# A change to a kernel

A Trainium2 kernel in raw Bass. Each change is traced through the code before it is run; then its result is given, and at the end why.

## The inputs

From the reference program:

~~~python
D_MODEL = 1024
BATCH = 1
SEQ = 256
DEPTH = 1
LRU_WIDTH = 1024
LRU_BLOCKS = 16
LRU_BLOCK_W = LRU_WIDTH // LRU_BLOCKS
CONV_WIDTH = 4
LRU_C = 8.0
HEAD_DIM = 64
N_Q_HEADS = 16
N_KV_HEADS = 4
Q_PER_KV = N_Q_HEADS // N_KV_HEADS
ATTN_WIDTH = N_Q_HEADS * HEAD_DIM
KV_WIDTH = N_KV_HEADS * HEAD_DIM
WINDOW = 128
BLOCK = 128
ROPE_THETA = 10000.0
D_FF = 2816
MACARON_SCALE = 0.5
NORM_EPS = 1e-6
MASK_VALUE = -1e30
IN_WIDTH = 2 * LRU_WIDTH + ATTN_WIDTH + 2 * KV_WIDTH + 2 * D_MODEL
IN_SPLITS = (
    LRU_WIDTH,
    2 * LRU_WIDTH,
    2 * LRU_WIDTH + ATTN_WIDTH,
    2 * LRU_WIDTH + ATTN_WIDTH + KV_WIDTH,
    2 * LRU_WIDTH + ATTN_WIDTH + 2 * KV_WIDTH,
    2 * LRU_WIDTH + ATTN_WIDTH + 2 * KV_WIDTH + D_MODEL,
)
DEPTH_2 = 2
CONV_WIDTH_2 = 512
CONV_GROUPS = 8
CONV_K = 3
MLA_HEADS = 8
MLA_Q_LORA = 256
MLA_KV_LORA = 128
MLA_NOPE = 64
MLA_ROPE = 32
MLA_V = 64
MLA_QK = MLA_NOPE + MLA_ROPE
DIL_PATTERNS = ((128, 1), (512, 4), (2048, 16))
DIL_HEADS = 8
def setup_inputs(seed=0):
    out = dict(first_inputs(seed))
    for name, value in second_inputs(seed + 1).items():
        if name != "x":
            out[name + "_2"] = value
    return out
def setup_inputs(seed=0):
    import zlib
    import numpy as np
    out = dict(_drawn_inputs(seed))
    spreads = {}
    factors = {'lru_b_a': 8.0,
     'lru_b_x': 8.0,
     'attn_sinks': 2.697,
     'ffn2_post_g': 3.133,
     'norm_g_2': 4.304,
     'b_gate_2': 4.319,
     'conv_b_2': 25.754,
     'q_a_norm_g_2': 8.0,
     'kv_a_norm_g_2': 8.0,
     'mla_q_norm_g_2': 8.0,
     'mla_k_norm_g_2': 8.0,
     'dil_q_norm_g_2': 30.447,
     'dil_k_norm_g_2': 30.14}
    for name, (base, spread) in spreads.items():
        noise = np.random.default_rng([zlib.crc32(name.encode()), seed]).standard_normal(out[name].shape)
        drawn = base * np.exp(spread * noise) if base else spread * noise
        out[name] = jnp.asarray(drawn.astype(out[name].dtype))
    for name, factor in factors.items():
        out[name] = (out[name] * factor).astype(out[name].dtype)
    return out
~~~

## The kernel

This version passes the check below. Parts that the changes do not touch are left out, as marked.

~~~python
import math
from contextlib import ExitStack
import concourse.bass as bass
import numpy as np
from concourse import mybir
F32 = mybir.dt.float32
F32R = mybir.dt.float32r
ALU = mybir.AluOpType
ACT = mybir.ActivationFunctionType
AX = mybir.AxisListType
P = 128
SEQ = 256
TOK = SEQ // P
D = 1024
KD = D // P
# ... lines 16 to 18 left out
LAYERS = 2
TILE = 1024
# ... lines 21 to 26 stand in the diff
HEAD = 64
HALF = HEAD // 2
Q_HEADS = 16
KV_HEADS = 4
LRU_C = 8.0
CONV1 = 4
MLA_HEADS = 8
NOPE = 64
ROPE2 = 32
QK = NOPE + ROPE2
DIL_HEADS = 8
DIL_GROUPS = 3
DILATIONS = (1, 4, 16)
DIL_BACK = 128
# ... lines 41 to 53 left out
LAYER_CHUNKS = 22
# ... lines 55 to 67 left out
        at, after = layer_at(layer), layer_at(layer + 1)
# ... lines 69 to 77 left out
        at, s = min(free)
# ... lines 79 to 87 left out
C_DIL = C_MASK2 + SEQ
# ... lines 89 to 94 left out
L_NORM, L_CONVW, L_CONVB, L_QA, L_KVA, L_DQ, L_DK, L_GQ = 0, 8, 20, 24, 26, 27, 30, 33
L_GK = L_GQ + ROPE2
L_GCOL = L_GK + ROPE2
# ... lines 98 to 101 left out
def At(base, layer=0, per=0):
    return base + layer * per
class Steps:
    def __init__(self, eng, sem):
        self.eng, self.sem, self.n = eng, sem, 0
    def mark(self, ins):
        ins.then_inc(self.sem, 1)
        self.n += 1
# ... lines 110 to 118 left out
def slope(g, h):
    return 2.0 ** (-8.0 * (g * DIL_HEADS + h + 1) / (DIL_GROUPS * DIL_HEADS))
def units_two_tiles(heads):
    return [(0, list(range(h, h + 8))) for h in range(0, heads, 8)] + [
# ... lines 123 to 148 stand in the diff
        squares = sb("squares", [P, 80])
        rstd = sb("rstd", [P, 80])
# ... lines 151 to 155 left out
        probs = sb("probs", [P, 1024])
        probs_t = sb("probs_t", [P, 1024])
# ... lines 158 to 170 stand in the diff
        bias_parts = sb("bias_parts", [BIAS_ROWS, 512], F32R)
        def view(at, *shape):
# ... lines 173 to 208 left out
        dil_v = view(256, DIL_GROUPS, TOK, 512)
        dil_q = view(3328, 4 * DIL_GROUPS, SEQ)
        dil_k = view(6400, 4 * DIL_GROUPS, SEQ)
# ... lines 212 to 216 left out
        mla_t = view(17664, 2 * MLA_HEADS, SEQ)
# ... lines 218 to 225 left out
        def slot(t):
            s = SLOT_OF[t]
            if s < BASE_SLOTS:
                return w_hi[:, s, :], w_lo[:, s, :]
            if s >= BASE_SLOTS + 4:
                return tail_hi[:, s - BASE_SLOTS - 4, :], tail_lo[:, s - BASE_SLOTS - 4, :]
            hi, lo, f = ((y2_hi, y2_lo, 4), (y2_hi, y2_lo, 0), (y1_hi, y1_lo, 4), (y1_hi, y1_lo, 0))[s - BASE_SLOTS]
            return [v[:, f:f + 4, :].rearrange("p f s -> p (f s)") for v in (hi, lo)]
        psum = ctx.enter_context(nc.psum_tensor("psum", [P, 8, 512], F32))
# ... lines 235 to 237 left out
            return base + 6 * i - 2 if i else base
        def hidden_count(f, i, toks):
# ... lines 240 to 245 stand in the diff
            return psum[:, b:8, :].rearrange("p b n -> p (b n)")[:, 0:n]
        raw_loaded = [sem(f"raw_loaded{i}") for i in range(RAW)]
# ... lines 248 to 251 left out
        lo_ready = sem("lo_ready")
        weights_used = sem("weights_used")
# ... lines 254 to 281 left out
        dve_freed = sem("dve_freed")
        scores_ready = sem("scores_ready")
        max_ready = sem("max_ready")
# ... lines 285 to 318 left out
        heads_turned = sem("heads_turned")
        heads_hi = sem("heads_hi")
        heads_lo = sem("heads_lo")
# ... lines 322 to 337 left out
        dil_copied = sem("dil_copied")
# ... lines 339 to 354 left out
        def freed(fill, layer=None):
# ... lines 356 to 431 left out
        def _(act):
# ... lines 433 to 439 left out
            def refill(done, most=2):
                nonlocal next_tile
                for _ in range(most):
                    if next_tile < ALL_TILES and FREE_AT[next_tile] <= done:
                        split_hi(next_tile)
                        next_tile += 1
            def pre_square(n, tok):
                if n == 0:
                    act.wait_ge(x_loaded[tok], 16)
                else:
                    act.wait_ge(x_ready, TOK * (n - 1) + tok + 1)
                act.activation(norm[:, tok, :], res[:, tok, :], ACT.Square,
                               accum_out=squares[:, tok:tok + 1]).then_inc(squares_ready, 1)
# ... lines 453 to 459 left out
            def x_copy(n, tok):
                for b in range(2):
                    act.wait_ge(norm_turned, 4 * n + 2 * tok + b + 1)
                    act.activation(x_hi[:, 4 * b:4 * b + 4, tok * P:(tok + 1) * P],
                                   psum[:, 4 + 2 * tok + b, :].rearrange("p (k s) -> p k s", s=P), ACT.Copy
                                   ).then_inc(norm_hi, 1)
            def load_pre(n):
                act.dma_start(pre_rows[n], gains[3 + n, :, :]).then_inc(pre_loaded[n], 16)
            def bank_copies(dst, f0, src, scale, done):
                for b in range(2):
                    act.activation(dst[:, f0 + 2 * b:f0 + 2 * b + 2, :].rearrange("p f s -> p (f s)"),
                                   src[:, 512 * b:512 * (b + 1)], ACT.Copy, scale=scale).then_inc(done, 1)
# ... lines 472 to 574 left out
            def probs_copy(u):
                act.wait_ge(probs_turned, u)
                act.activation(probs_t[:, 0:512], psum[:, 4, :], ACT.Copy).then_inc(probs_act, 1)
# ... lines 578 to 732 left out
            for l in range(LAYERS):
# ... lines 734 to 741 stand in the diff
                for q in range(1, 4):
# ... lines 743 to 750 stand in the diff
                    z = norm[:, (j + 1) % 2, :].rearrange("p (t n) -> p t n", t=TOK)
# ... lines 752 to 755 left out
                    act.activation(z, pair(fill_of(1 + j)), ACT.Copy).then_inc(act_freed, 1)
# ... lines 757 to 761 left out
                def dil_copy(j):
# ... lines 763 to 774 stand in the diff
                    if c > 1:
                        refill(t)
                    if c == 1:
                        act.wait_ge(bias_loaded, At(16, l, 16))
                        act.activation(bias_parts[:, :], bias_stage, ACT.Copy).then_inc(bias_split, 1)
                    if c == 3:
# ... lines 781 to 785 left out
                        act.activation(mla_v.rearrange("p t (h n) -> p (t h) n", n=HEAD), up[:, :, NOPE:P],
                                       ACT.Copy).then_inc(up_copied, 1)
# ... lines 788 to 813 left out
                    if c == 16:
                        act.activation(a_z, pair(fill_of(c - 1)).rearrange("p b (f s) -> p (b f) s", s=SEQ), ACT.Tanh,
                                       scale=0.5).then_inc(silu_tanh, 1)
                    if 17 <= c <= 22:
                        i = c - 17
                        act.activation(ga_t[:, i // 2, :, (i % 2) * 512:(i % 2 + 1) * 512], pair(fill_of(c - 1)),
                                       ACT.Tanh, scale=0.5).then_inc(act_freed, 1)
# ... lines 821 to 823 left out
                    if c == 2:
                        act.wait_ge(lora_turned, At(1, l, 1))
                        for k in range(3):
                            gain = lp[:, L_QA + k:L_QA + k + 1]
                            act.activation(y2_hi[:, 4 + k, :], wide(4, 1024)[:, k * SEQ:(k + 1) * SEQ], ACT.Copy,
# ... lines 829 to 835 stand in the diff
                        for r in range(2):
                            act.wait_ge(mla_turned, At(r + 1, l, 4))
                            act.activation(mla_t[0:QK, 4 * r:4 * r + 4, :].rearrange("p h s -> p (h s)"),
# ... lines 839 to 847 stand in the diff
                            act.activation(mla_t[0:QK, 4 * r:4 * r + 4, :].rearrange("p h s -> p (h s)"),
                                           wide((6, 4)[r % 2], 1024)[0:QK, :], ACT.Copy,
                                           scale=lp[0:QK, L_GCOL + r // 2:L_GCOL + r // 2 + 1]
                                           ).then_inc(mla_copied, 1)
                    if c == 2:
# ... lines 853 to 858 left out
                        for tok in range(TOK):
                            act.activation(qk[:, tok, 0:MLA_HEADS, :].rearrange("p h n -> p (h n)"),
                                           wide(2 * ((3 + tok) % 2), MLA_HEADS * QK), ACT.Copy).then_inc(act_freed, 1)
                        refill(t + 6)
                    if c == 14:
                        act.wait_ge(heads_turned, At(3, l, 2))
                        bank_copies(y1_hi, 4, wide(4, 1024), 0.5, heads_hi)
                    if c == 17:
                        act.wait_ge(ya_ready, At(1, l, 1))
                        act.activation(y1_hi[:, 0:4, :], a_z, ACT.Copy, scale=0.5).then_inc(ya_hi, 1)
                        if l + 1 < LAYERS:
# ... lines 870 to 877 stand in the diff
                act.wait_ge(merged_turned, At(3, l, 2))
                bank_copies(x_hi, 0, wide(4, 1024), 0.5, merged_hi)
# ... lines 880 to 884 left out
                if l + 1 < LAYERS:
# ... lines 886 to 893 stand in the diff
            act.wait_ge(layer_loaded, 16 * LAYERS)
        @block.vector
        def _(dve):
            step = Steps(dve, dve_step)
            next_tile = 0
            def split_lo(t):
                hi, lo = slot(t)
                dve.wait_ge(hi_ready, t + 1)
                dve.tensor_tensor(lo, raw[:, t % RAW, :], hi.bitcast(F32), ALU.subtract).then_inc(lo_ready, 1)
            def refill(done, most=2):
                nonlocal next_tile
                for _ in range(most):
                    if next_tile < ALL_TILES and FREE_AT[next_tile] <= done:
                        split_lo(next_tile)
                        next_tile += 1
            def rest(out_, in_, scale, hi):
                return dve.scalar_tensor_tensor(out_, in_, scale, hi.bitcast(F32), ALU.mult, ALU.subtract)
            def bank_rests(lo, hi, f0, src, scale, copied, n, done):
                for b in range(2):
                    fs = slice(f0 + 2 * b, f0 + 2 * b + 2)
                    dve.wait_ge(copied, (n + (b + 1)))
                    rest(lo[:, fs, :].rearrange("p f s -> p (f s)"), src[:, 512 * b:512 * (b + 1)], scale,
                         hi[:, fs, :].rearrange("p f s -> p (f s)")).then_inc(done, 1)
# ... lines 917 to 1024 left out
            def negated_max(n, width):
                return dve.tensor_reduce(scores_max[:, 0:n], rows(n, width), AX.X, ALU.max, negate=True)
            def probs_copy(u, blocks):
                dve.wait_ge(probs_turned, u)
                n = (blocks - 4) * P
                dve.tensor_copy(probs_t[:, 512:512 + n], psum[:, 5, 0:n]).then_inc(probs_dve, 1)
# ... lines 1031 to 1257 left out
            for l in range(LAYERS):
                base = At(LAYER_AT, l, LAYER_TILES)
                dve.wait_ge(layer_loaded, At(16, l, 16))
                step.mark(dve.tensor_scalar(lp[:, L_DQ:L_DQ + 3], lp[:, L_DQ:L_DQ + 3], HEAD ** -0.5, None, ALU.mult))
                step.mark(dve.tensor_scalar(lp[:, L_GCOL:L_GCOL + 1], lp[:, L_GCOL:L_GCOL + 1], QK ** -0.5, None, ALU.mult))
# ... lines 1263 to 1269 stand in the diff
                def z_of(n):
                    return norm[:, n, :].rearrange("p (t n) -> p t n", t=TOK)
                def dil_sum(j):
                    dve.wait_ge(dil_squares, At(j + 1, l, 6))
                    at = 8 + 16 * (j % 2)
                    dve.tensor_reduce(squares[:, at:at + 16], probs[:, :].rearrange("p (h n) -> p h n", n=HEAD), AX.X,
                                      ALU.add).then_inc(dil_sums, 1)
                def dil_norm(j):
                    at = 8 + 16 * (j % 2)
# ... lines 1279 to 1297 left out
                def last_values():
                    dve.wait_ge(values_ready, At(UB + UNITS_LAYER, l, UNITS_LAYER))
                    recip_sums(DIL_HEADS, 2 * DIL_HEADS)
                    divide_rows(y_tok[:, 1, :], psum[:, 7, :], DIL_HEADS, DIL_HEADS).then_inc(values_read, 1)
                    dve.wait_ge(values_read, At(6, l, 4))
                    dve.tensor_tensor(y_tok, y_tok, z_of(1), ALU.mult).then_inc(heads_ready, 1)
                def add_product(m, h):
                    part = slice(h * 512, (h + 1) * 512)
                    fill = fill_of(LAYER_CHUNKS) + 2 * m + h
                    if m == 0:
                        gated(merged2[:, :, part], ga_t[:, 0, :, part], fill).then_inc(dve_freed, 1)
                        return
                    gated(merge_tmp2, ga_t[:, m, :, part], fill).then_inc(dve_freed, 1)
                    dve.wait_ge(*freed(fill, l))
# ... lines 1312 to 1315 left out
                        step.link(ins)
                UB = len(UNITS1)
# ... lines 1318 to 1328 stand in the diff
                            mask_scores(un, qt, len(heads), mask_causal)
# ... lines 1330 to 1343 stand in the diff
                    if c == 14:
                        dve.wait_ge(weights_used, t)
# ... lines 1346 to 1350 left out
                    if c == 15:
                        conv2((2,))
                        dve.wait_ge(weights_used, t)
# ... lines 1354 to 1357 left out
                    if c == 16:
                        dve.wait_ge(silu_tanh, At(3, l, 3))
                        step.link(dve.scalar_tensor_tensor(
                            flat_rows(a_z), flat_rows(a_z), 1.0, pair(fill_of(15)).rearrange("p b n -> p (b n)"),
                            ALU.add, ALU.mult))
                        dve.sem_inc(dve_freed, 1)
# ... lines 1364 to 1369 stand in the diff
                        low = slice(BIAS_REST, BIAS_ROWS)
                        dve.tensor_tensor(bias_parts[low, :], bias_stage[low, :], bias_parts[low, :].bitcast(F32), ALU.subtract
# ... lines 1372 to 1383 left out
                    if c == 2:
                        dil_sum(0)
                        for k in range(3):
# ... lines 1387 to 1394 stand in the diff
                        divide_rows(y_tok[:, 1, :], psum[:, 7, :], MLA_HEADS, MLA_HEADS).then_inc(values_read, 1)
                        step.mark(dve.memset(conv_in[:, :, 0:CONV2 - 1], 0.0))
# ... lines 1397 to 1399 left out
                    if c == 2:
                        dil_norm(0)
# ... lines 1402 to 1415 stand in the diff
                        refill(t + 5)
                        refill(t + 6)
# ... lines 1418 to 1420 left out
                    if c == 4:
                        dve.tensor_reduce(squares[:, 56:72], qk_sq[:, 1, :, :], AX.X, ALU.add).then_inc(mla_sums, 1)
# ... lines 1423 to 1427 left out
                    if c == 6:
                        for n, at in enumerate((L_GQ, L_GK)):
                            part = qk[:, :, n * MLA_HEADS:(n + 1) * MLA_HEADS, NOPE:]
                            gain = lp[:, at:at + ROPE2].unsqueeze(1).unsqueeze(1)
# ... lines 1432 to 1434 left out
                    if c == 7:
                        half = ROPE2 // 2
                        c_, s_ = (rope2[:, j, :, :].unsqueeze(2).broadcast_to([P, TOK, 2 * MLA_HEADS, half])
# ... lines 1438 to 1442 left out
                    if c == 11:
                        dve.wait_ge(values_ready, At(UB + 1, l, UNITS_LAYER))
                        recip_sums(0, MLA_HEADS)
                        divide_rows(y_tok[:, 0, :], psum[:, 6, :], MLA_HEADS, 0).then_inc(values_read, 1)
# ... lines 1447 to 1449 left out
                    if c == 17:
                        dve.wait_ge(values_ready, At(UB + 7, l, UNITS_LAYER))
                        recip_sums(0, DIL_HEADS)
                        divide_rows(y_tok[:, 0, :], psum[:, 6, :], DIL_HEADS, 0).then_inc(values_read, 1)
# ... lines 1454 to 1460 stand in the diff
                dve.wait_ge(weights_used, t + 2)
                add_product(2, 0)
# ... lines 1463 to 1465 left out
                dve.wait_ge(weights_used, t + 4)
# ... lines 1467 to 1472 left out
                dve.tensor_tensor(res[:, 0, :], res[:, 0, :], wide(4, D), ALU.add).then_inc(x_ready, 1)
                if l + 1 < LAYERS:
                    refill(t + 5)
# ... lines 1476 to 1486 stand in the diff
                        dve.wait_ge(weights_used, t + (10, 12)[h])
                        dve.tensor_tensor(res[:, 1, part], res[:, 1, part], psum[:, 6 + h, :], ALU.add
# ... lines 1489 to 1491 left out
        def _(pe):
            def three(out_, lh, rh, start, stop, skip=False):
                (l_hi, l_lo), (r_hi, r_lo) = lh, rh
                for n, (a, b) in enumerate(((l_hi, r_hi), (l_hi, r_lo), (l_lo, r_hi))):
                    ins = pe.matmul(out_, a, b, start=start and n == 0, stop=stop and n == 2, skip_group_check=skip)
                return ins
            def rows_product(t, tok, xs, ks, width, out_of, first, last):
                stride = max(width, 512)
                for n0 in range(0, width, 512):
                    n1 = min(n0 + 512, width)
                    for j, k in enumerate(ks):
                        lh = [v[:, k, tok * P:(tok + 1) * P] for v in xs]
# ... lines 1504 to 1506 left out
            def dense(t, xs, ks, width, out_of, first, last):
# ... lines 1508 to 1510 left out
                ins.then_inc(weights_used, 1)
            def one_half(t, tok, xs, ks, width, out_of, first, last):
                if tok == 0:
                    pe.wait_ge(lo_ready, t + 1)
                ins = rows_product(t, tok, xs, ks, width, out_of, first, last)
                if tok:
                    ins.then_inc(weights_used, 1)
                return ins
            def dense_features(t, q, out_):
                pe.wait_ge(lo_ready, (t + 1))
                for f in range(4):
                    for j in range(2):
                        k = 2 * q + j
                        lh = [w[:, j * 512 + f * P:j * 512 + (f + 1) * P] for w in slot(t)]
# ... lines 1525 to 1530 stand in the diff
            def turn_norm(n, tok):
# ... lines 1532 to 1637 left out
            def first_chunks(n, base, widths, begun=0):
                for tok in range(TOK):
                    for c in range(2):
                        for q in range(4):
                            if tok == 0 and c == 1 and q == 3:
                                turn_norm(n, 1)
                            if tok or 4 * c + q >= begun:
                                norm_product(n, base + 4 * c + q, tok, q, pair(c)[:, tok, :], widths[c])
# ... lines 1646 to 1654 stand in the diff
                pe.wait_ge(probs_dve, u)
            def turn_probs(u, blocks):
                pe.wait_ge(exp_done, u)
                for b in range(blocks):
                    ins = turn(wide(4, 1024)[:, b * P:(b + 1) * P], probs[:, b * P:(b + 1) * P])
                ins.then_inc(probs_turned, 1)
            def values(outs):
                for out_, blocks, vs in outs:
                    for n, (b, v) in enumerate(zip(blocks, vs)):
                        ins = pe.matmul(out_, probs_t[:, b * P:(b + 1) * P], v, start=n == 0,
                                        stop=n == len(blocks) - 1)
                ins.then_inc(values_ready, 1)
# ... lines 1667 to 1671 left out
            def q_rows(h, qt):
                return q_t[HEAD * (h % 2):HEAD * (h % 2 + 1), h // 2, qt * P:(qt + 1) * P]
            def k_rows(h, width):
                return k_t[HEAD * (h % 2):HEAD * (h % 2 + 1), h // 8, 0:width]
# ... lines 1676 to 1734 left out
            for c in range(2, MIX_CHUNKS - 1):
# ... lines 1736 to 1739 left out
                def unit_scores():
                    qt, heads = UNITS1[u]
                    width = P * (qt + 1)
                    if u:
                        probs_read(At(u))
                    else:
# ... lines 1746 to 1752 stand in the diff
                    if c == 11 and q == 2:
# ... lines 1754 to 1799 left out
            for l in range(LAYERS):
                base = At(LAYER_AT, l, LAYER_TILES)
                UB = len(UNITS1)
                def unit_items(u):
# ... lines 1804 to 1819 stand in the diff
                        pe.wait_ge(values_read, At(3, l, 4))
                    if u == 7:
                        pe.wait_ge(values_read, At(4, l, 4))
                    if u < len(UNITS_MLA):
                        qt, heads = UNITS_MLA[u]
                        values([(psum[:, 6 + qt, h * HEAD:(h + 1) * HEAD], [n * (qt + 1) + s for s in range(qt + 1)],
                                 [mla_v[:, s, h * HEAD:(h + 1) * HEAD] for s in range(qt + 1)])
# ... lines 1827 to 1836 stand in the diff
                        for tok in range(TOK):
                            ins = turn(wide(4, 1024)[:, f * SEQ + tok * P:f * SEQ + (tok + 1) * P],
                                       y_tok[:, tok, f * P:(f + 1) * P])
                    ins.then_inc(heads_turned, 1)
                def turn_dil(j):
# ... lines 1842 to 1844 left out
                    else:
                        pe.wait_ge(dil_copied, At(j, l, 6))
# ... lines 1847 to 1864 left out
                for c in range(2, LAYER_CHUNKS):
                    t = chunk_at(base, c)
                    u = c - 9
                    fill = fill_of(c)
                    fill_ready(fill, l)
                    if 16 <= c:
# ... lines 1871 to 1873 left out
                        for tok in range(TOK):
                            pe.matmul(pair(fill)[:, tok, :], sel_r[:, g * P:(g + 1) * P], bias_parts[:, :],
                                      start=True, stop=False)
# ... lines 1877 to 1882 stand in the diff
                        if c == 2 and q == 1:
# ... lines 1884 to 1892 left out
                        if c == 8 and q == 1:
                            pe.wait_ge(mla_ready, At(1, l, 1))
                            turn_mla(0)
                            pe.wait_ge(dil_copied, At(6, l, 6))
                            turn_mla(1)
# ... lines 1898 to 1918 stand in the diff
                        pe.wait_ge(*freed(1, l))
                        for tok in range(TOK):
                            if tok:
                                pe.wait_ge(*freed(2, l))
                            for k in range(2):
                                if tok == 0:
                                    pe.wait_ge(lo_ready, (t + (5 + k)))
# ... lines 1926 to 1929 left out
                                if tok:
                                    ins.then_inc(weights_used, 1)
                        pe.wait_ge(dil_copied, At(1, l, 6))
                        dense(t + 6, (y2_hi[:, 6:, :], y2_lo[:, 6:, :]), (0,), 1024,
                              lambda tok, n0, n1: wide(4 + 2 * tok, 1024)[:, n0:n1], True, True)
                def turn_merged(half):
                    pe.wait_ge(merged_ready, At(3 + half, l, 2))
                    out_ = second_half(fill_of(LAYER_CHUNKS) + 4) if half else wide(4, 1024)
# ... lines 1938 to 1940 left out
                                       merged2[:, tok, (4 * half + f) * P:(4 * half + f + 1) * P])
# ... lines 1942 to 1957 stand in the diff
                        for q in range(2):
                            if m == 2 and h == 0:
# ... lines 1960 to 1971 stand in the diff
    tiles = []
    def chunk(w, c0, width=512, ks=2):
# ... lines 1974 to 2002 left out
    for at in (xbr, gate, g_lru, g_attn):
# ... lines 2004 to 2021 left out
        for at in [dq + 1024] + [dk + 512 * g for g in range(3)] + [dv + 512 * g for g in range(3)] + [
                b_z, c_z, a_c, a_x, a_b, a_z] + [gates + 512 * g for g in range(GATE_CHUNKS)]:
# ... lines 2024 to 2032 left out
def constants():
    c = np.zeros((P, N_CONST), np.float32)
    c[:, C_IDENT:C_IDENT + P] = np.eye(P)
    q, s = np.arange(P)[:, None], np.arange(SEQ)[None, :]
# ... lines 2037 to 2045 stand in the diff
        table = np.stack([np.cos(ang), np.sin(ang)]).astype(np.float32).reshape(2, TOK, P, half)
# ... lines 2047 to 2080 left out
    for at in (0, BIAS_REST):
# ... lines 2082 to 2097 left out
~~~

## The check

Each version is built for the chip and then run in the instruction-level simulator with its race detector on. The run must end, and the outputs must be finite and agree with the reference within bounds. A version can fail by a data race, a semaphore race, a deadlock, NaN or inf, wrong values, a read of memory that it has not written, or a refusal by the build. The simulator fills memory that was never written with NaN and refuses most reads of bytes that still belong to an earlier tile.

## Change 1, to the kernel above

~~~diff
--- before.py
+++ after.py
@@ -21,6 +21,7 @@
 RAW = 4
 BASE_SLOTS = 4
 TAIL_SLOTS = 4
+ROW = 2048
 FFN_TAIL = 12864
 BIG = 1e33
 NEG = -1e30
@@ -123,26 +124,28 @@
         (1, list(range(h, h + 4))) for h in range(0, heads, 4)]
 def even_odd(heads):
     return heads[0::2] + heads[1::2]
-DIL_UNITS = [(0, [h, h + 2]) for h in (0, 1, 4, 5)] + [(1, [h]) for h in range(DIL_HEADS)]
+DIL_UNITS = [(qt, [h, h + 1]) for qt in range(TOK) for h in range(0, DIL_HEADS, 2)]
+STRIDE = 2
+DIL_BLOCKS = [(0, 0), (0, 1), (1, None), (2, None)]
 UNITS1 = [(qt, even_odd(heads)) for qt, heads in units_two_tiles(Q_HEADS)]
 UNITS_MLA = units_two_tiles(MLA_HEADS)
 UNITS_LAYER = len(UNITS_MLA) + len(DIL_UNITS)
 def block_program(nc, x, weights, consts, params1, gains, lru_w, layer_params, gate_bias, selectors, out):
     ctx = ExitStack()
     with ctx:
-        def sb(name, shape, dt=F32):
-            return ctx.enter_context(nc.sbuf_tensor(name, shape, dt))
+        def sb(name, shape, dt=F32, align=32):
+            return ctx.enter_context(nc.sbuf_tensor(name, shape, dt, align_bytes=align))
         def sem(name):
             return ctx.enter_context(nc.semaphore(name))
         raw = sb("raw", [P, RAW, TILE])
-        w_hi = sb("w_hi", [P, BASE_SLOTS, TILE], F32R)
-        w_lo = sb("w_lo", [P, BASE_SLOTS, TILE], F32R)
-        x_hi = sb("x_hi", [P, KD, SEQ], F32R)
-        x_lo = sb("x_lo", [P, KD, SEQ], F32R)
-        y1_hi = sb("y1_hi", [P, KD, SEQ], F32R)
-        y1_lo = sb("y1_lo", [P, KD, SEQ], F32R)
-        y2_hi = sb("y2_hi", [P, KD, SEQ], F32R)
-        y2_lo = sb("y2_lo", [P, KD, SEQ], F32R)
+        w_hi = sb("w_hi", [P, BASE_SLOTS, TILE], F32R, ROW)
+        w_lo = sb("w_lo", [P, BASE_SLOTS, TILE], F32R, ROW)
+        x_hi = sb("x_hi", [P, KD, SEQ], F32R, ROW)
+        x_lo = sb("x_lo", [P, KD, SEQ], F32R, ROW)
+        y1_hi = sb("y1_hi", [P, KD, SEQ], F32R, ROW)
+        y1_lo = sb("y1_lo", [P, KD, SEQ], F32R, ROW)
+        y2_hi = sb("y2_hi", [P, KD, SEQ], F32R, ROW)
+        y2_lo = sb("y2_lo", [P, KD, SEQ], F32R, ROW)
         res = sb("res", [P, TOK, D])
         norm = sb("norm", [P, TOK, D])
         cst = sb("cst", [P, N_CONST])
@@ -158,13 +161,13 @@
         ident = cst[:, C_IDENT:C_IDENT + P]
         mask_window = cst[:, C_MASK1:C_MASK1 + SEQ]
         mask_causal = cst[:, C_MASK2:C_MASK2 + SEQ]
-        dil_dist = cst[:, C_DIL:C_DIL + DIL_GROUPS * SEQ].rearrange("p (g s) -> p g s", g=DIL_GROUPS)
+        dil_dist = cst[:, C_DIL:C_DIL + DIL_GROUPS * SEQ]
         rope1 = cst[:, C_ROPE1:C_ROPE1 + 2 * TOK * HALF].rearrange("p (c t i) -> p c t i", c=2, t=TOK)
         rope2 = cst[:, C_ROPE2:N_CONST].rearrange("p (c t i) -> p c t i", c=2, t=TOK)
         ARENA = 21760
         arena_at = nc.sbuf_base
         arena = sb("arena", [P, ARENA])
-        tail_at = arena_at + 4 * FFN_TAIL
+        tail_at = -(-(arena_at + 4 * FFN_TAIL) // ROW) * ROW
         tail_hi = nc.alloc_sbuf_tensor_at("tail_hi", [P, TAIL_SLOTS, TILE], F32R, offset=tail_at)
         tail_lo = nc.alloc_sbuf_tensor_at("tail_lo", [P, TAIL_SLOTS, TILE], F32R, offset=tail_at + 4 * TAIL_SLOTS * TILE)
         sel_r = sb("sel_r", [BIAS_ROWS, GATE_CHUNKS * P], F32R)
@@ -240,6 +243,10 @@
             return (FF_STEPS + 1) * f + i + 1 + (toks[0] if len(toks) == 1 else 0)
         def pair(fill):
             return psum[:, 2 * (fill % 2):2 * (fill % 2) + 2, :]
+        def strided(v):
+            return v.rearrange("p (a r) -> p r a", r=STRIDE)
+        def grouped(v):
+            return v.rearrange("p (r a) -> p r a", r=STRIDE)
         def second_half(fill):
             return pair(fill).rearrange("p b n -> p (b n)")
         def wide(b, n):
@@ -734,8 +741,6 @@
                 base = At(LAYER_AT, l, LAYER_TILES)
                 act.wait_ge(layer_loaded, At(16, l, 16))
                 if l:
-                    pre_square(3 + l, 1)
-                    refill(base)
                     refill(base)
                 x_copy(3 + l, 1)
                 act.dma_start(bias_stage, gate_bias[l, :, :]).then_inc(bias_loaded, 16)
@@ -743,8 +748,8 @@
                     refill(base + q)
                 rows_mla = [[(j * P * (qt + 1), (j + 1) * P * (qt + 1), qt * MLA_HEADS + h)
                              for j, h in enumerate(heads)] for qt, heads in UNITS_MLA]
-                rows_dil = [[(j * 3 * P * (qt + 1), (j + 1) * 3 * P * (qt + 1), qt * DIL_HEADS + h)
-                             for j, h in enumerate(heads)] for qt, heads in DIL_UNITS]
+                rows_dil = [[(j * 512, (j + 1) * 512, qt * DIL_HEADS + h) for j, h in enumerate(heads)]
+                            for qt, heads in DIL_UNITS]
                 rows2 = rows_mla + rows_dil
                 UB = len(UNITS1)
                 def dil_chunk(j):
@@ -763,12 +768,15 @@
                     act.wait_ge(dil_turned, At(j + 1, l, 6))
                     dst, g = (dil_q, j) if j < 3 else (dil_k, j - 3)
                     gain = lp[:, (L_DQ, L_DK)[j // 3] + g:(L_DQ, L_DK)[j // 3] + g + 1]
-                    act.activation(dst[:, 4 * g:4 * g + 4, :].rearrange("p f s -> p (f s)"), wide(4, 1024), ACT.Copy,
-                                   scale=gain).then_inc(dil_copied, 1)
+                    turned = wide(4, 1024)
+                    for f in range(4):
+                        ins = act.activation(grouped(dst[:, 4 * g + f, :]), strided(turned[:, f * SEQ:(f + 1) * SEQ]),
+                                             ACT.Copy, scale=gain)
+                    ins.then_inc(dil_copied, 1)
                 for c in range(1, LAYER_CHUNKS + 2):
                     t = chunk_at(base, c)
                     u = c - 9
-                    if 1 <= u:
+                    if 1 <= u <= UNITS_LAYER:
                         probs_copy(At(UB + u, l, UNITS_LAYER))
                     if c == 4:
                         dil_copy(1)
@@ -829,7 +837,7 @@
                                            scale=gain).then_inc(lora_hi, 1)
                     if c == 4:
                         act.activation(qk_sq, qk, ACT.Square).then_inc(mla_squares, 1)
-                    if 0 <= u:
+                    if 0 <= u < UNITS_LAYER:
                         exps(At(UB + u + 1, l, UNITS_LAYER), rows2[u])
                     refill(t + 2)
                     if c == 8:
@@ -839,9 +847,15 @@
                                            wide((6, 4)[r % 2], 1024)[0:QK, :], ACT.Copy,
                                            scale=lp[0:QK, L_GCOL + r // 2:L_GCOL + r // 2 + 1]
                                            ).then_inc(mla_copied, 1)
-                    if c == 23:
-                        probs_copy(At(UB + UNITS_LAYER, l, UNITS_LAYER))
                     refill(t + 3)
+                    if c == 21:
+                        act.wait_ge(heads_turned, At(4, l, 2))
+                        turned = wide(4, 1024)
+                        for f in range(4):
+                            ins = act.activation(strided(y2_hi[:, f, :]), grouped(turned[:, f * SEQ:(f + 1) * SEQ]),
+                                                 ACT.Copy, scale=0.5)
+                            if f % 2:
+                                ins.then_inc(heads_hi, 1)
                     if c == 8:
                         for r in range(2, 4):
                             act.wait_ge(mla_turned, At(r + 1, l, 4))
@@ -870,8 +884,6 @@
                             load_layer(l + 1)
                             load_pre(4 + l)
                 t = chunk_at(base, LAYER_CHUNKS + 2)
-                act.wait_ge(heads_turned, At(4, l, 2))
-                bank_copies(y2_hi, 0, wide(4, 1024), 0.5, heads_hi)
                 refill(t)
                 refill(t + 1)
                 refill(t + 2)
@@ -886,8 +898,9 @@
                     refill(t + 5)
                     pre_square(4 + l, 0)
                     refill(t + 6, 1)
+                    x_copy(4 + l, 0)
                     refill(t + 7, 1)
-                    x_copy(4 + l, 0)
+                    pre_square(4 + l, 1)
                     for j in range(8, 12):
                         refill(t + j, 1)
                 step.restart()
@@ -1263,7 +1276,6 @@
                 if l:
                     pre_scale(3 + l, 1)
                     refill(base)
-                    refill(base)
                 x_rest(3 + l, 1)
                 for q in range(1, 4):
                     refill(base + q)
@@ -1318,11 +1330,11 @@
                 for c in range(1, LAYER_CHUNKS + 2):
                     t = chunk_at(base, c)
                     u = c - 9
-                    if 1 <= u:
-                        probs_copy(At(UB + u, l, UNITS_LAYER), 8 if u <= len(UNITS_MLA) else 6)
+                    if 1 <= u <= UNITS_LAYER:
+                        probs_copy(At(UB + u, l, UNITS_LAYER), 8)
                     if c > 1:
                         refill(t)
-                    if 0 <= u:
+                    if 0 <= u < UNITS_LAYER:
                         un = At(UB + u + 1, l, UNITS_LAYER)
                         if u < len(UNITS_MLA):
                             qt, heads = UNITS_MLA[u]
@@ -1330,14 +1342,14 @@
                             negated_max(len(heads), P * (qt + 1)).then_inc(max_ready, 1)
                         else:
                             qt, heads = DIL_UNITS[u - len(UNITS_MLA)]
-                            width = P * (qt + 1)
                             dve.wait_ge(scores_ready, un)
-                            for n, (h, g) in enumerate((h, g) for h in heads for g in range(DIL_GROUPS)):
-                                step.mark(dve.scalar_tensor_tensor(
-                                    probs[:, n * width:(n + 1) * width], dil_dist[:, g, SEQ - width:], -slope(g, h),
-                                    wide(4, 1024)[:, n * width:(n + 1) * width], ALU.mult, ALU.add))
+                            for n, h in enumerate(heads):
+                                for g, lo, hi, at in ((0, 0, 256, 256 * qt), (1, 256, 384, 512), (2, 384, 512, 640)):
+                                    step.mark(dve.scalar_tensor_tensor(
+                                        probs[:, 512 * n + lo:512 * n + hi], dil_dist[:, at:at + hi - lo],
+                                        -slope(g, h), psum[:, 4 + n, lo:hi], ALU.mult, ALU.add))
                             step.sync()
-                            negated_max(len(heads), DIL_GROUPS * width).then_inc(max_ready, 1)
+                            negated_max(len(heads), 512).then_inc(max_ready, 1)
                     if c == 11 or c == 12:
                         dve.wait_ge(silu_tanh, At(c - 10, l, 3))
                         gated(z_of(c - 11), z_of(c - 11), fill_of(c - 1)).then_inc(dve_freed, 1)
@@ -1364,6 +1376,8 @@
                         dve.tensor_tensor(a_z, a_z, a_y, ALU.mult).then_inc(ya_ready, 1)
                     if c == 23:
                         add_product(0, 1)
+                    if 4 <= c <= 7:
+                        dil_sum(c - 2)
                     refill(t + 1)
                     if c == 1:
                         dve.wait_ge(bias_split, At(1, l, 1))
@@ -1387,8 +1401,6 @@
                             dve.wait_ge(lora_hi, At((2, 2, 3)[k], l, 3))
                             rest(y2_lo[:, 4 + k, :], wide(4, 1024)[:, k * SEQ:(k + 1) * SEQ],
                                  lp[:, L_QA + k:L_QA + k + 1], y2_hi[:, 4 + k, :]).then_inc(lora_lo, 1)
-                    if 4 <= c <= 7:
-                        dil_sum(c - 2)
                     if c == 13:
                         dve.wait_ge(values_ready, At(UB + 3, l, UNITS_LAYER))
                         recip_sums(MLA_HEADS, 2 * MLA_HEADS)
@@ -1402,14 +1414,21 @@
                     if c == 4:
                         dve.wait_ge(mla_squares, At(1, l, 1))
                         dve.tensor_reduce(squares[:, 40:56], qk_sq[:, 0, :, :], AX.X, ALU.add).then_inc(mla_sums, 1)
-                    if c == 23:
-                        probs_copy(At(UB + UNITS_LAYER, l, UNITS_LAYER), 6)
+                    if c == 20:
+                        last_values()
                     if c in (22, 23):
                         dve.wait_ge(weights_used, (t + 2))
                         add_product(c - 22, 0)
-                    if c == 23:
-                        last_values()
                     refill(t + 3)
+                    if c == 21:
+                        turned = wide(4, 1024)
+                        for f in range(4):
+                            if f % 2 == 0:
+                                dve.wait_ge(heads_hi, At(6 + f // 2 + 1, l, 4))
+                            ins = rest(strided(y2_lo[:, f, :]), grouped(turned[:, f * SEQ:(f + 1) * SEQ]), 0.5,
+                                       strided(y2_hi[:, f, :]))
+                            if f % 2:
+                                ins.then_inc(heads_lo, 1)
                     if c == 2:
                         dil_sum(1)
                         refill(t + 4)
@@ -1454,7 +1473,6 @@
                         dve.wait_ge(ya_hi, At(1, l, 1))
                         rest(y1_lo[:, 0:4, :], a_z, 0.5, y1_hi[:, 0:4, :]).then_inc(ya_lo, 1)
                 t = chunk_at(base, LAYER_CHUNKS + 2)
-                bank_rests(y2_lo, y2_hi, 0, wide(4, 1024), 0.5, heads_hi, At(6, l, 4), heads_lo)
                 add_product(1, 1)
                 refill(t)
                 refill(t + 1)
@@ -1476,11 +1494,10 @@
                     pre_scale(4 + l, 0)
                     refill(t + 6, 1)
                     x_rest(4 + l, 0)
-                    refill(t + 7, 1)
-                    for j in range(8, 12):
-                        refill(t + j, 1)
                     dve.wait_ge(weights_used, t + 12)
                     dve.tensor_tensor(res[:, 1, :], res[:, 1, :], wide(6, D), ALU.add).then_inc(x_ready, 1)
+                    for j in range(7, 12):
+                        refill(t + j, 1)
                 else:
                     for h in range(2):
                         part = slice(512 * h, 512 * (h + 1))
@@ -1525,6 +1542,15 @@
                         rh = [v[:, k, :] for v in (x_hi, x_lo)]
                         ins = three(out_[:, f // 2, (f % 2) * SEQ:(f % 2 + 1) * SEQ], lh, rh,
                                     k == 0 and f % 2 == 0, k == KD - 1, skip=True)
+                ins.then_inc(weights_used, 1)
+            def dense_strided(t, q, out_):
+                pe.wait_ge(lo_ready, t + 1)
+                for tok in range(TOK):
+                    for j, k in enumerate((2 * q, 2 * q + 1)):
+                        lh = [strided(v[:, k, :])[:, tok, :]
+                              for v in (x_hi, x_lo)]
+                        rh = [w[:, 512 * j:512 * (j + 1)] for w in slot(t)]
+                        ins = three(out_[:, tok, :], lh, rh, k == 0, k == KD - 1)
                 ins.then_inc(weights_used, 1)
             def turn(out_, in_):
                 return pe.transpose(out_, in_, ident)
@@ -1646,9 +1672,9 @@
             def fill_ready(fill, l=None):
                 if fill >= 2:
                     pe.wait_ge(*freed(fill - 2, l))
-            def scores(u, items, width):
-                for n, (q_, k_) in enumerate(items):
-                    ins = pe.matmul(wide(4, 1024)[:, n * width:(n + 1) * width], q_, k_, start=True, stop=True)
+            def scores(u, items):
+                for out_, q_, k_ in items:
+                    ins = pe.matmul(out_, q_, k_, start=True, stop=True)
                 ins.then_inc(scores_ready, 1)
             def probs_read(u):
                 pe.wait_ge(probs_act, u)
@@ -1746,7 +1772,10 @@
                         pe.wait_ge(q_copied, 1)
                         pe.wait_ge(q_copied_b, 1)
                         pe.wait_ge(k_copied, 1)
-                    scores(u, [(q_rows(h, qt), k_rows(h, width)) for h in heads], width)
+                    half = len(heads) // 2
+                    order = [n + half * b for n in range(half) for b in range(2)]
+                    scores(u, [(wide(4, 1024)[:, n * width:(n + 1) * width], q_rows(heads[n], qt),
+                                k_rows(heads[n], width)) for n in order])
                 for q in range(4):
                     if c == 13:
                         pe.wait_ge(heads_lo, q + 1)
@@ -1804,16 +1833,17 @@
                     if u < len(UNITS_MLA):
                         qt, heads = UNITS_MLA[u]
                         width = P * (qt + 1)
-                        return [(mla_t[0:QK, h, qt * P:(qt + 1) * P], mla_t[0:QK, MLA_HEADS + h, 0:width])
-                                for h in heads], width
+                        return [(wide(4, 1024)[:, n * width:(n + 1) * width], mla_t[0:QK, h, qt * P:(qt + 1) * P],
+                                 mla_t[0:QK, MLA_HEADS + h, 0:width]) for n, h in enumerate(heads)]
                     qt, heads = DIL_UNITS[u - len(UNITS_MLA)]
-                    width = P * (qt + 1)
+                    own = slice(qt * P, (qt + 1) * P)
                     items = []
-                    for h in heads:
-                        r = slice(HEAD * (h % 2), HEAD * (h % 2 + 1))
-                        items += [(dil_q[r, 4 * g + h // 2, qt * P:(qt + 1) * P], dil_k[r, 4 * g + h // 2, 0:width])
-                                  for g in range(DIL_GROUPS)]
-                    return items, width
+                    for g, lo, hi, keys in ((0, 0, 256, slice(0, SEQ)), (1, 256, 384, own), (2, 384, 512, own)):
+                        for n, h in enumerate(heads):
+                            r = slice(HEAD * n, HEAD * (n + 1))
+                            items.append((psum[:, 4 + n, lo:hi], dil_q[r, 4 * g + h // 2, own],
+                                          dil_k[r, 4 * g + h // 2, keys]))
+                    return items
                 def unit_values(u):
                     probs_read(At(UB + u + 1, l, UNITS_LAYER))
                     if u == 3:
@@ -1827,10 +1857,9 @@
                                 for n, h in enumerate(heads)])
                     else:
                         qt, heads = DIL_UNITS[u - len(UNITS_MLA)]
-                        values([(psum[:, 6 + qt, h * HEAD:(h + 1) * HEAD],
-                                 [(n * DIL_GROUPS + g) * (qt + 1) + s for g in range(DIL_GROUPS) for s in range(qt + 1)],
-                                 [dil_v[:, g, s, h * HEAD:(h + 1) * HEAD] for g in range(DIL_GROUPS)
-                                  for s in range(qt + 1)]) for n, h in enumerate(heads)])
+                        values([(psum[:, 6 + qt, h * HEAD:(h + 1) * HEAD], [4 * n + b for b in range(4)],
+                                 [dil_v[:, g, qt if s_ is None else s_, h * HEAD:(h + 1) * HEAD]
+                                  for g, s_ in DIL_BLOCKS]) for n, h in enumerate(heads)])
                 def turn_heads(count):
                     pe.wait_ge(heads_ready, (count + -2))
                     for f in range(4):
@@ -1877,6 +1906,8 @@
                     for q in range(4):
                         if 12 <= c <= 15:
                             dense_features(t + q, q, pair(fill))
+                        elif 7 <= c <= 9 or c == 11:
+                            dense_strided(t + q, q, pair(fill))
                         else:
                             dense(t + q, (x_hi, x_lo), (2 * q, 2 * q + 1), 512,
                                   lambda tok, n0, n1: pair(fill)[:, tok, :], q == 0 and c < 16, q == 3)
@@ -1898,21 +1929,23 @@
                         if c == 8 and q == 2:
                             turn_mla(2)
                             turn_mla(3)
-                        if q == 0 and 0 <= u:
+                        if q == 0 and 0 <= u < UNITS_LAYER:
                             if u:
                                 probs_read(At(UB + u, l, UNITS_LAYER))
                             else:
                                 pe.wait_ge(mla_copied, At(4, l, 4))
-                            scores(u, *unit_items(u))
-                        if q == 1 and 1 <= u:
+                            scores(u, unit_items(u))
+                        if q == 1 and 1 <= u <= UNITS_LAYER:
                             unit_values(u - 1)
+                        if c == 21 and q == 1:
+                            turn_heads(At(4, l, 2))
                         if c == 14 and q == 2:
                             pe.wait_ge(max_ready, At(UB + u + 1, l, UNITS_LAYER))
                             turn_heads(At(3, l, 2))
                     if c == 14:
                         pe.wait_ge(heads_lo, At(6, l, 4))
-                    if 0 <= u:
-                        turn_probs(At(UB + u + 1, l, UNITS_LAYER), 8 if u < len(UNITS_MLA) else 6)
+                    if 0 <= u < UNITS_LAYER:
+                        turn_probs(At(UB + u + 1, l, UNITS_LAYER), 8)
                     if c in (2, 3):
                         turn_dil(c - 2)
                     if c == 2:
@@ -1942,16 +1975,9 @@
                     ins.then_inc(merged_turned, 1)
                 for m in range(3):
                     t = chunk_at(base, LAYER_CHUNKS + m)
-                    u = LAYER_CHUNKS + m - 9
-                    if u < UNITS_LAYER:
-                        probs_read(At(UB + u, l, UNITS_LAYER))
-                        scores(u, *unit_items(u))
-                        unit_values(u - 1)
                     xs = ((y1_hi, y1_lo), (y1_hi[:, 4:, :], y1_lo[:, 4:, :]), (y2_hi, y2_lo))[m]
                     if m == 0:
                         pe.wait_ge(ya_lo, At(1, l, 1))
-                    if m == 2:
-                        turn_heads(At(4, l, 2))
                     for h in range(2):
                         fill = fill_of(LAYER_CHUNKS) + 2 * m + h
                         fill_ready(fill, l)
@@ -1960,12 +1986,8 @@
                                 pe.wait_ge(heads_lo, At(7 + q, l, 4))
                             dense(t + (2 * h + q), xs, (2 * q, 2 * q + 1), 512,
                                   lambda tok, n0, n1: pair(fill)[:, tok, :], q == 0, q == 1)
-                            if m == 1 and h == 1 and q == 0:
-                                unit_values(u)
                             if m == 2 and h == 1 and q == 0:
                                 turn_merged(0)
-                        if u < UNITS_LAYER and (m, h) in ((0, 1), (1, 0)):
-                            turn_probs(At(UB + u + 1, l, UNITS_LAYER), 6)
                 out_products(chunk_at(base, LAYER_CHUNKS + 3), lambda: turn_merged(1), At(4, l, 4),
                              4 + l if l + 1 < LAYERS else None)
 def weight_tiles(named):
@@ -2037,9 +2059,15 @@
     back = P + q - s
     c[:, C_MASK1:C_MASK1 + SEQ] = np.where((back >= 0) & (back < P), 0.0, NEG)
     c[:, C_MASK2:C_MASK2 + SEQ] = np.where(back >= 0, 0.0, NEG)
-    for g, dil in enumerate(DILATIONS):
-        ok = (back >= 0) & (back % dil == 0) & (back <= dil * DIL_BACK)
-        c[:, C_DIL + g * SEQ:C_DIL + (g + 1) * SEQ] = np.where(ok, back, BIG)
+    place = np.arange(SEQ)
+    token = STRIDE * (place % (SEQ // STRIDE)) + place // (SEQ // STRIDE)
+    tiles = [(0, 0, place), (0, 1, place), (1, 0, place[:P]), (2, 0, place[:P])]
+    at = C_DIL
+    for g, qt, keys in tiles:
+        dist = token[qt * P:(qt + 1) * P, None] - token[keys][None, :]
+        ok = (dist >= 0) & (dist % DILATIONS[g] == 0) & (dist <= DILATIONS[g] * DIL_BACK)
+        c[:, at:at + len(keys)] = np.where(ok, dist, BIG)
+        at += len(keys)
     for at, half in ((C_ROPE1, HALF), (C_ROPE2, ROPE2 // 2)):
         inv = np.float32(10000.0) ** (-np.arange(half, dtype=np.float32) / np.float32(half))
         ang = np.arange(SEQ, dtype=np.float32)[:, None] * inv[None, :]
~~~

### Trace

1. The diff, in order.
 - `ROW = 2048`.
 - `DIL_UNITS` becomes 8 units of two heads; new `STRIDE` and `DIL_BLOCKS`.
 - `sb` takes `align`; `w_*`, `x_*`, `y1_*`, `y2_*` are aligned to 2048 B. `dil_dist` becomes flat; `tail_at` is rounded up.
 - New views `strided` and `grouped`.
 - ACT: `pre_square(·,1)` moves to the end of the previous layer; one `refill(base)` goes; `rows_dil` uses width 512; `dil_copy` permutes; loops are bounded by `UNITS_LAYER`; the last head copies move to c == 21.
 - DVE: the same bounds; new distance adds; `dil_sum` moves earlier; `last_values` moves to c == 20; rests move to c == 21; `x_ready` moves ahead of refills 7 to 11.
 - PE: `dense_strided`; `scores` takes outputs; interleaved heads; `turn_heads` moves to c == 21; the merge loop loses its units.
 - `constants` fills a new distance table.

2. Unit counts. `units_two_tiles(8)` gives 1 + 2 = 3 MLA units. The dilated units are four with qt 0, then four with qt 1, so `UNITS_LAYER` is 11, formerly 15. With `u = c - 9`, scores run at c = 9..19, copies at c = 10..20 (`1 <= u <= UNITS_LAYER`), and values of u-1 at c = 10..20. PE's `range(2, LAYER_CHUNKS)` reaches 21. The 11 copies on ACT and the 11 on DVE match the PE waits, and `rows2` has 11 entries.

3. Banks 6 and 7. Is a tile overwritten before it is divided? The `values_read` wait for u == 3 is `At(3, l, 4)`, the c == 11 divide of bank 6. The wait for u == 7 is `At(4, l, 4)`, the c == 13 divide of bank 7. Unit 7 is the first dilated unit with qt 1. At c == 17 DVE waits `UB + 7`, meaning units 0..6: three MLA and four qt-0 units. The counts agree.

4. The permutation. `strided` reads column 2a+r as (r, a), and `grouped` writes it to place 128r+a. The table has `token = 2*(place % 128) + place // 128`, the same map. V and the gate must be permuted too. Counting back from the gates at c = 16..21, a_z is 15, a_b 14, a_x 13, a_c 12, c_z 11, b_z 10, and dv 9, 8, 7. The branch `7 <= c <= 9 or c == 11` therefore hits dv and c_z. At c == 12 DVE gates `fill_of(11)` into `z_of(1)`, which `last_values` multiplies. b_z stays unpermuted for MLA.

5. Distances. Dilations 4 and 16 need even distance, hence the same parity, hence the query's own tile. Dilation 1 keeps both tiles. Table offsets are 0, 256, 512, 640, and the DVE loop reads `256 * qt`, 512, 640; the total of 768 fills the old space of 3*256. Odd-tile distances equal even-tile ones for groups 1 and 2, so one 128-wide piece serves both. Value blocks `4*n+b` pair with (0,0), (0,1), (1,own), (2,own), the order of the score columns. Every row keeps its diagonal, so no softmax row is wholly masked.

6. Row tiles in PSUM. Interleaved heads use partitions 0-63 and 64-127, different row groups that may overlap. The Trainium skill's PSUM page says two row tiles writing one bank and quadrant collide. For the dilated units head n writes only bank 4+n. In `UNITS1` at width 128, the order 0,4,1,5,... puts even heads in bank 4 and odd heads in bank 5. At width 256 the list is h, h+2, h+1, h+3 with order 0,2,1,3: bank 4 even, bank 5 odd. A bank never sees both row groups. The increment sits on the last matmul; the TensorE page states that matmuls complete in program order.

7. Banks 4 and 5 at the end. `unit_values(10)` at c = 20 waits on both `probs_act` and `probs_dve`, so the copies have been read before `turn_heads` at c == 21 overwrites. ACT reads f 0,1 (bank 4) and increments after f = 1; only then does DVE read bank 4, while ACT is on bank 5. `heads_hi` stands at 6 after c == 14, and the waits are 7 and 8. The next writer printed is `turn_merged(0)`, in m == 2 after `heads_lo` waits 7 and 8, which cover DVE's reads. No collision remains.

8. Deadlock around c = 20/21. DVE's `last_values` waits for PE c = 20, q = 1. That needs ACT's copy at the start of c = 20 and DVE's own, both earlier in their queues. PE at c = 21 needs `heads_ready`, from DVE c = 20. ACT c = 21 needs `heads_turned`, and DVE c = 21 needs `heads_hi`. The chain has no backward edge among printed lines.

9. Layer boundary. DVE now waits `weights_used, t + 12` before refills 7..11, and ACT's `pre_square(·,1)` waits for that `x_ready`. Could an output tile up to t+11 still be unsplit? The tok-0 add of `wide(4, D)` precedes `refill(t + 5)` and needs the sum over all of K and D, so all eight tiles have already been split. ACT's `x_copy(·,0)` and DVE's `x_rest` still precede the new wait. Whether the omitted `out_products` starts next-layer products before its tok-1 half ends is not printed.

10. Removed waits and earlier writes. `y2_hi[:, 0:4]` is now written at c == 21, earlier than before. Its bytes are also weight slots, and the window in which a tile may live there is in left-out lines. `dil_sum(c - 2)` moves ahead of omitted DVE lines that might hold a norm reading the same `squares` half; this too is not shown. Printed `dil_sum(1)` and `dil_norm(0)` still precede c = 4.

11. Space. The rounded tail ends at most 2047 B later: 4*(12864 + 8192) = 84224, plus 2047 is 86271, below 4*21760 = 87040. The aligned tensors are multiples of 2048 B, so only the first needs padding, under 2 KiB. The SBUF total cannot be formed from the printed tensors.

12. Operands. The distance add has one PSUM input. A parity slice keeps dim 0 as the partitions and steps two elements in the free dimension, and `bitcast` keeps the element width. DVE and ACT write these strided outputs to SBUF. `dense_strided` starts at k = 0 and stops at k = 7 in each token's own bank, as the group requires.

13. Weighing. No printed line yields a fault. The riskiest new access is the c == 21 read and overwrite of banks 4 and 5, closed by `probs_read` and `heads_lo`. Remaining doubt is the early `y2` write, the refill order and space. The forecast is a pass.

Verdict before the run: it passes the check (chance of passing: 73 in 100).

### Result

The version failed with a data race.

~~~text
PsumBankConflict: PSUM bank conflict (core 0): DVE READ(psum) and the earlier PE WRITE(psum) both use PSUM bank 2, partitions 0-31, and nothing orders them: the earlier instruction is PE instruction #4672 and engine DVE is only synchronized with PE instructions through #4666.
Prior Instruction I-10641 :  PE Matmult out=[dt.float32@psum_set+1024:[[4096, 128], [1, 512]]] in=[dt.float32r@w_hi_set+512:[[4096, 128], [1, 512]], dt.float32r@y1_lo_set+1792:[[2048, 128], [1, 128]]] start_tensor_calc=False stop_tensor_calc=True tile_size=(128, 128) tile_position=(0, 0) 
Current Instruction I-4624 : DVE TensorScalarPtr out=[dt.float32@arena_set+19712:[[21760, 128], [1, 1024]]] in=[dt.float32@arena_set+14080:[[21760, 128], [1024, 2], [1, 512]], 1, dt.float32@psum_set+1024:[[4096, 128], [1, 1024]]] op0=AluOpType.add reverse0=False op1=AluOpType.mult reverse1=False apply_transpose=False is_tensor_scalar_addr=False is_scalar_tensor_tensor=True is_tensor_tensor_scan=False negate_second_output=False  update:S[dve_freed]++1
~~~

## Trying a fix

DVE reads banks 2 and 3 in a gated product and raises `dve_freed`, while PE #4672 writes bank 2. `y1_lo` at 1792 is feature 7, token tile 0, so the write is from the second tile of a product of merge m = 1. The contiguous output fits `merge_tmp2`. Product (1, 0) has its own wait, which leaves `add_product(1, 1)`. Its second tile starts with six matmuls, #4667 to #4672; DVE is ordered only through #4666, the first tile's end. The deleted `bank_rests` had waited through `heads_hi` for m = 2's `turn_heads`, hence for both tiles. The repair must wait for `weights_used` to reach `t`, as its neighbours do. Bounding `probs_copy` likewise removed the visible wait of `add_product(0, 1)` and of ACT's gates at c = 21 and 22; these get it too, though left-out lines likely cover ACT.

~~~diff
--- before.py
+++ after.py
@@ -824,4 +824,5 @@
                                        scale=0.5).then_inc(silu_tanh, 1)
                     if 17 <= c <= 22:
+                        act.wait_ge(weights_used, t)
                         i = c - 17
                         act.activation(ga_t[:, i // 2, :, (i % 2) * 512:(i % 2 + 1) * 512], pair(fill_of(c - 1)),
@@ -1376,4 +1377,5 @@
                         dve.tensor_tensor(a_z, a_z, a_y, ALU.mult).then_inc(ya_ready, 1)
                     if c == 23:
+                        dve.wait_ge(weights_used, t)
                         add_product(0, 1)
                     if 4 <= c <= 7:
@@ -1474,4 +1476,5 @@
                         rest(y1_lo[:, 0:4, :], a_z, 0.5, y1_hi[:, 0:4, :]).then_inc(ya_lo, 1)
                 t = chunk_at(base, LAYER_CHUNKS + 2)
+                dve.wait_ge(weights_used, t)
                 add_product(1, 1)
                 refill(t)
~~~

Each wait covers the last weight tile of the product being read, and matmuls complete in order, so both token banks are finished. The old head and probability waits stood at or beyond these points, so a new cycle is unlikely; the tiles needed should already be split. No space changes. The remaining risk is a fault this race hid: the delayed refills around `out_products`, the early `y2` write, or the next layer's start. A pass is more likely than not. Chance of passing: 77 in 100.

The patched version passed the check.

The pass confirms that the unordered read of the m = 1, h = 1 product is closed (the patched version was not run on a chip). The patch cures the fault and keeps the whole change. Neither the wait for `add_product(0, 1)` nor that for the ACT gates is proven needed. At c = 17 to 20 `probs_copy` already orders the ACT gates. For c = 21 and 22 the try guessed at left-out lines.

## Why change 1 failed

`add_product` waits for no product before `gated` in the printed lines, so its caller must order the read behind the last matmul of that product. Before the change `add_product(1, 1)` had this order only by way of the head chain that stood just above it, which c == 21 now holds.

The Trainium skill's PSUM page says a TensorE write with a VectorE read on one bank and quadrant raises `PSUM_COLLISION` and mostly returns wrong data, so an overlapping run on the chip is harmed; not run.

The trace in hindsight. No step visited `add_product(1, 1)` or `add_product(0, 1)`. Step 1 noted that "the merge loop loses its units", but step 10, on removed waits, treated only the earlier `y2_hi` write and `dil_sum`. Step 7 followed the moved head copies through banks 4 and 5 and ended "No collision remains", without asking what else the moved lines had ordered. Step 13's "No printed line yields a fault" was therefore false, and its list of remaining doubts left this one out.

The removed `bank_rests` line is directly followed by `add_product(1, 1)`. Comparing callers would have shown the gap: `dve.wait_ge(weights_used, (t + 2))` precedes `add_product(c - 22, 0)`, and nothing of the kind directly precedes `add_product(0, 1)` or `add_product(1, 1)`. Step 2 counted the bounded `probs_copy` calls but did not ask what order the dropped ones had given.

The doubts left in steps 9 to 11 (refill order, the early `y2` write, space) stand unchanged in the patched version, so the check found no fault there.

To carry over. When a change moves or deletes a block that waits on another engine, check every later access, on the engine that waited and on engines that it signals, to memory that any other engine also uses, since a wait also gives the order that the signalling engine had from its own waits: a remaining wait, or a chain of waits, must still order it against each conflicting access. Here that is the PSUM read against the last matmul of its product.
